# An encoder layer: gated feed-forward, attention beside cosine-sine mixing, gated feed-forward

A Trainium2 kernel in Tile, and a series of changes to it. Each change is traced through the code, then its result is given.

Each operand of a large fp32 product is split into a rounded high part and a remainder in `F32R`, and `product` adds three TensorE products into one PSUM bank. Weights arrive by DMA into `raw` tiles, and ScalarE or VectorE, or `rest_by_dma` for some low parts, write their parts into 1024-element slots of `ring`, of places lent from `at`, or of `more`. `ffn` runs its first group with plain products and the later groups with the seven half-size products of `seven`, keeping activations in the places of `at`; the mix stage between the two `ffn` calls runs named steps in the sequence of `ORDER`. `manual_schedule` covers the PE and SP engines during `ffn`, while Tile derives the waits from the tile accesses. All matmul results use eight PSUM banks of tag `bank`.

## The inputs

The reference program's inputs, by name, type and shape:

~~~text
x: float32 [1, 512, 1024]
ffn1_norm: float32 [1024]
ffn1_w_gate: float32 [1024, 2752]
ffn1_w_up: float32 [1024, 2752]
ffn1_w_down: float32 [2752, 1024]
mix_norm: float32 [1024]
w_in: float32 [1024, 1280]
fnet_w: float32 [4, 128, 128]
fnet_b: float32 [4, 128]
q_norm: float32 [64]
k_norm: float32 [64]
w_out: float32 [1024, 1024]
ffn2_norm: float32 [1024]
ffn2_w_gate: float32 [1024, 2752]
ffn2_w_up: float32 [1024, 2752]
ffn2_w_down: float32 [2752, 1024]
final_norm: float32 [1024]
~~~

## The kernel

This version passes the check below. Parts that the changes do not touch are left out, as marked.

~~~python
import concourse.bass as bass
import concourse.tile as tile
from concourse import mybir
from concourse._compat import with_exitstack
from concourse.masks import make_identity
F32 = mybir.dt.float32
F32R = mybir.dt.float32r
BF16 = mybir.dt.bfloat16
AF = mybir.ActivationFunctionType
ALU = mybir.AluOpType
AX = mybir.AxisListType
P = 128
S = 512
D = 1024
KD = D // P
F = 2752
NF = F // P
FT = F - NF * P
NC = 2 * NF + 1
HD = 64
EPS = 1e-6
WARM = 9
FURTHER = 48
FURTHER_IN = "f0", "f1", "f2", "f3"
ROOM = 64
NS = 12
GROUPS1 = ((0, "t", 1, 2), range(3, 9), range(9, 15), range(15, 21))
GROUPS2 = ((0, "t", 1), range(2, 8), range(8, 14), range(14, 21))
PLACES = 7
HALF = S // 2
USES = "a11", "a12", "s1", "s2", "s4", "s3", "a22"
PIECES = (0, 2, 2, 0, 2, 1, 1)
KH = KD // 2
SKIP = 16
LAST = 3
CUT = 1, P // 2
HI_DVE = ("f0", "f1")
SWAP_DMA = ("q1", "q2", "q3")
ORDERED = {getattr(mybir.EngineType, e) for e in ("PE", "DVE", "Activation", "Pool", "SP")}
ORDER = """
wk.r wq0.r wv.r wk.h wk.l wq0.h k.0 cos k.1 wv.h wq1.r wq0.l k.2 k.3 wv.l wq2.r k.4 k.5 k.6 k.7 k.sw k.rc k.rs
q0.0 f0.r q0.1 q0.2 q0.3 k.sq n1.c n1.m wq1.h n1.p wq1.l q0.4 q0.5 q0.6 q0.7 wq2.h q0.rc v.0 wq3.r q0.sw wq2.l
q1.0 k.pq k.s0 f2.r q0.rs q0.ah v.1 v.2 v.3 q0.sq q0.bh k.s1 k.s2 kw q0.al v.4 v.5 v.6 kp km n1.t n1.b v.7
wq3.h q0.bl pos vt wq3.l k1.2 q0.pq q1.1 q1.2 q0.s0 k1.0 k1.1 k1.3 vp q1.3 q1.4 q1.5 q1.6 q1.7 k0.0 k0.2 v0.h
k0.1 f1.r k0.3 s001 s000 q0.s1 q1.sw q0.s2 v0.l f0.h q1.sd s002 s010 m001 q1.sq q1.pq s003 q2.0 q2.1 q2.2 q2.3
m002 m010 q1.s0 e010 q2.4 q2.5 e001 q2.6 f0.l v1.h q2.7 m003 m000 e002 e003 s011 e000 t000 t001 h001 q1.rc
# ... lines 47 to 70 left out
"""
def asf(ap):
    return ap.bitcast(F32)
@with_exitstack
def encoder(ctx, tc, A, out):
    nc = tc.nc
    cp = ctx.enter_context(tc.tile_pool(name="const", bufs=1))
    wp = ctx.enter_context(tc.tile_pool(name="weights", bufs=3))
    ring = cp.tile([P, NS * KD * P + 2 * ROOM], F32R, name="ring")
    taken = []
    def room(pool, n):
        pool.tile([P, n // 4], F32, name=f"room{len(rooms)}")
        rooms.append(n)
    rooms = []
    room(cp, 192)
    tp = ctx.enter_context(tc.tile_pool(name="temps", bufs=2))
    pp = ctx.enter_context(tc.tile_pool(name="psum", bufs=8, space=bass.MemoryType.PSUM))
    def bank(name):
        return pp.tile([P, S], F32, tag="bank", name=name)
    gx = cp.tile([P, 4 * KD + KD * S], F32, name="gx")
    gains = gx[:, : 4 * KD].rearrange("p (n k) -> p n k", k=KD)
    xt = gx[:, 4 * KD :].rearrange("p (k s) -> p k s", s=S)
    x = [xt[:, k, :] for k in range(KD)]
    hh = [ring[:, k * KD * P : k * KD * P + S] for k in range(KD)]
    hl = [ring[:, k * KD * P + S : (k + 1) * KD * P] for k in range(KD)]
    def in_order():
        return tc.manual_schedule(engines={mybir.EngineType.PE, mybir.EngineType.SP})
    def run(steps):
        for _, f, a in steps:
            f(*a)
    def lows(lo, src, hi):
        nc.vector.tensor_tensor(out=lo, in0=src, in1=asf(hi), op=ALU.subtract)
    def slot_at(tile, i, rooms=0):
        o = i * KD * P + rooms * ROOM
        return tile[:, o : o + KD * P]
    slots = [slot_at(ring, i, int(i >= KD + 2)) for i in range(NS)]
    def further(tile, i, rooms=0):
        o = i * KD * P + rooms * ROOM + FURTHER
        return tuple(tile[:, o + j * KD * P : o + (j + 1) * KD * P].rearrange("p (a b) -> p a b", b=P) for j in range(2))
    plain = slots[KD:]
# ... lines 111 to 117 left out
    def raw_tile(src, name, n=KD):
        raw = wp.tile([P, KD, P], F32, tag="raw", name=f"raw_{name}")
# ... lines 120 to 124 left out
    def parts_of(n):
        return (slice(0, CUT[1]), slice(CUT[1], HALF)) if n == CUT[0] else (slice(0, HALF),)
    def weights(src, name, n=KD, raw=None, by_dma=False, skip=0):
        raw = raw or raw_tile(src, name, n)
        hi, lo = weight_slots(n, skip)
        if name in HI_DVE:
            nc.vector.tensor_copy(hi[:, :n, :], raw[:, :n, :])
        else:
            nc.scalar.copy(hi[:, :n, :], raw[:, :n, :])
        if by_dma:
            rest_by_dma(lo, hi, src)
        else:
            lows(lo[:, :n, :], raw[:, :n, :], hi[:, :n, :])
        return hi, lo
    def product(ps, whi, wlo, mhi, mlo, first, last, cut=False):
        nc.tensor.matmul(ps, whi, mhi, start=first, stop=False)
        for t in parts_of(CUT[0]) if cut else (slice(0, ps.shape[-1]),):
            nc.tensor.matmul(ps[:, t], whi, mlo[:, t], start=False, stop=False)
        nc.tensor.matmul(ps, wlo, mhi, start=False, stop=last)
    class Norm:
        def __init__(self, n):
            self.n = n
            self.acc = tp.tile([P, S], F32, tag="acc", name=f"acc{n}")
            self.r = cp.tile([P, 4], F32, name=f"r{n}")
            self.ms = cp.tile([P, 4], F32, name=f"ms{n}")
            self.rb = cp.tile([P, S], F32, tag="rb", bufs=2, name=f"rb{n}")
# ... lines 151 to 164 left out
        def square(self, k, t=slice(0, S)):
            sq = self.acc if k == 0 else tp.tile([P, S], F32, tag="sq", name=f"sq{self.n}_{k}_{t.start}")
            nc.scalar.activation(sq[:, t], x[k][:, t], AF.Square)
            return sq
        def sums(self, k):
            sq = self.square(k)
            if k:
                nc.vector.tensor_tensor(out=self.acc, in0=self.acc, in1=sq, op=ALU.add)
        def add(self, k):
            self.scale(k)
            self.sums(k)
        def column(self, parts, c0=0, c1=4):
            ps = bank(f"ss{self.n}_{c0}")
            for c in range(c0, c1):
                self.sum(ps, c, parts)
            self.mean(ps, c0, c1)
            self.power(c0, c1)
        def sum(self, ps, c, parts, first=True, last=True, **how):
            for i, p in enumerate(parts):
                nc.tensor.matmul(
# ... lines 185 to 193 left out
        def power(self, c0, c1):
            cs = slice(c0, c1)
            nc.gpsimd.tensor_tensor(out=self.r[:, cs], in0=self.ms[:, cs], in1=mhalf[:, cs], op=ALU.pow)
        def turn(self, ps, c):
            r = self.r[:, c : c + 1].to_broadcast([P, P])
            nc.tensor.transpose(ps[:, c * P : (c + 1) * P], r, ident)
        def row(self, c0=0, c1=4):
            ps = bank(f"rp{self.n}_{c0}")
            for c in range(c0, c1):
                self.turn(ps, c)
            t = slice(c0 * P, c1 * P)
            nc.scalar.copy(self.rb[:, t], ps[:, t])
            return ps
        def rows(self, c0, c1):
            pss = [bank(f"rp{self.n}_{c0}{i}") for i in range(2)]
            for ps in pss:
                for c in range(c0, c1):
                    self.turn(ps, c)
            t = slice(c0 * P, c1 * P)
            nc.scalar.copy(self.rb[:, t], pss[1][:, t])
            return pss[0]
    def ffn(norm, after, wgu, wd, wdt, groups, opening, closing):
        n_ = norm.n
        n_plain = len(groups[0])
        with tc.tile_pool(name=f"act{n_}", bufs=1) as ap, tc.tile_pool(name=f"sums{n_}", bufs=2) as sp:
            room(ap, 192)
            at = ap.tile([P, PLACES, 2, S], F32R, name=f"at{n_}")
            room(ap, 192)
            rt = ap.tile([P, 7, 2, KH, HALF], F32R, name=f"rt{n_}")
            wt, raws = [], {}
            free, where = list(range(PLACES)), {}
            def place(j):
                where[j] = free.pop(0)
                return where[j]
            own, shared = slots[:KD], slots[KD:]
            tw = [
                ring[:, 3 * i * KD * P : 3 * i * KD * P + PLACES * LAST * P]
                .rearrange("p (m c) -> p m c", c=LAST * P) for i in range(2)
            ]
            def gate(c, between={}, by_dma=False):
                whi, wlo = weights(wgu[c], f"gu{n_}_{c}", by_dma=by_dma)
                ps = bank(f"gu{n_}_{c}")
                for k in range(KD):
                    between.get(k, int)()
                    product(ps, whi[:, k, :], wlo[:, k, :], hh[k], hl[k], k == 0, k == KD - 1)
                return ps
            def tail_weights():
                raw = wp.tile([P, D], F32, tag="raw", name=f"rawt{n_}")
                nc.sync.dma_start(out=raw[0:FT], in_=wdt)
                nc.sync.dma_start(out=raw[FT:P], in_=wdt)
                thi = slot()
                plain.insert(0, plain.pop())
                nc.scalar.copy(thi, raw)
                for i in range(2):
                    c = slice(i * S, (i + 1) * S)
                    wt.append(tp.tile([P, S], F32R, tag="sq", name=f"wt{n_}_{i}"))
                    nc.scalar.copy(wt[i][0:FT], asf(thi[0:FT, c]))
                    lows(wt[i][FT:P], raw[FT:P, c], thi[FT:P, c])
            part = {n: rt[:, i] for i, n in enumerate(("b11", "b22", "b21", "t1", "t2", "t3", "t4"))}
            def operands(rp, i0, i1):
                for i in range(i0, i1):
                    b = sp.tile([P, 4, HALF], F32, tag="raw_g", name=f"b{n_}_{i}")
# ... lines 256 to 261 left out
                    t = sp.tile([P, 4, HALF], F32, tag=("s12", "s34")[i % 2], bufs=1, name=f"t{n_}_{i}")
# ... lines 263 to 280 left out
            def prepare(j):
                g = sp.tile([P, KD * P], F32, tag="raw_g", name=f"raw_g{n_}_{j}")
                u = wp.tile([P, KD * P], F32, tag="raw", name=f"raw_u{n_}_{j}")
# ... lines 284 to 286 left out
                s12 = sp.tile([P, 2 * S], F32, tag="s12", bufs=1, name=f"s12_{n_}_{j}")
                s34 = sp.tile([P, 2 * S], F32, tag="s34", bufs=1, name=f"s34_{n_}_{j}")
                w = {}
                def both(names, src):
                    hi, lo = (take() for _ in range(2))
                    nc.scalar.copy(hi, src)
# ... lines 293 to 315 left out
            def seven(js, done):
                done = [done]
                banks = {}
                count = iter(range(84 * len(js)))
                def multiply(ps, wn, on, w, first):
                    (whi, wlo), (mhi, mlo) = w[wn], (part[on][:, i] for i in range(2))
                    for i in range(KH):
# ... lines 323 to 330 left out
                def kept(ps, n, j):
                    t = sp.tile([P, HALF], F32, tag=n, name=f"{n}{n_}_{j}")
                    nc.scalar.copy(t, ps)
                    return t
                def step(j, w, n):
                    b = banks.setdefault(j, {})
                    if n == 0:
                        b["r"] = bank(f"r{n_}_{j}")[:, :HALF]
                        multiply(b["r"], "a11", "b11", w, True)
                        b["p1"] = kept(b["r"], "p1", j)
                    elif n == 1:
                        ps = bank(f"p2{n_}_{j}")[:, :HALF]
                        multiply(ps, "a12", "b21", w, True)
                        b["g"] = tp.tile([P, S], F32, tag="g", name=f"g{n_}_{j}")
                        nc.vector.tensor_tensor(out=b["g"][:, HALF:], in0=ps, in1=b["p1"], op=ALU.add)
                    elif n == 3:
                        b["q"] = bank(f"q{n_}_{j}")[:, :HALF]
                        multiply(b["q"], "s1", "t1", w, True)
                        b["p5"] = kept(b["q"], "p5", j)
                    elif n == 4:
                        multiply(b["r"], "s2", "t2", w, False)
                        b["u2"] = kept(b["r"], "u2", j)
                    elif n == 5:
                        multiply(b["q"], "s4", "b22", w, False)
                        nc.vector.tensor_tensor(out=b["g"][:, :HALF], in0=b["q"], in1=b["u2"], op=ALU.add)
                        nc.scalar.activation(b["g"], b["g"], AF.Silu)
                    elif n == 6:
                        multiply(b["r"], "s3", "t3", w, False)
                        b["u"] = tp.tile([P, S], F32, tag="u", name=f"u{n_}_{j}")
                        nc.scalar.copy(b["u"][:, :HALF], b["r"])
                        nc.vector.tensor_tensor(
                            out=b["u"][:, :HALF], in0=b["u"][:, :HALF], in1=b["p5"], op=ALU.add
                        )
                    elif n == 9:
                        multiply(b["r"], "a22", "t4", w, False)
                        u, i = b["u"], place(j)
                        h, l = at[:, i, 0], at[:, i, 1]
                        nc.scalar.copy(u[:, HALF:], b["r"])
                        nc.vector.tensor_tensor(out=u, in0=b["g"], in1=u, op=ALU.mult)
                        nc.scalar.copy(h, u)
                        lows(l, u, h)
                        del banks[j]
                for s in range(7 * len(js)):
# ... lines 374 to 381 left out
                    if i + 1 < len(js):
                        for _ in range(PIECES[n]):
                            f, *a = ahead.pop(0)
                            f(*a)
                return lambda: step(js[-1], done[-1][0], 9)
            def down(d, group, gi):
                js = [j for j in group if j != "t"]
                src, halves_ = wd[d][:, js[0] : js[-1] + 1, :], closing and gi == len(groups) - 1 and d >= KD - LAST
                raw = raws[d] = raw_tile(src, f"dn{n_}_{d}_{gi}", len(js))
                whi, wlo = weights(src, "", len(js), raw, skip=SKIP if halves_ else 0)
                if halves_:
                    token_weights(d, js)
                w = wt[d // 4][:, d % 4 * P : (d % 4 + 1) * P]
                def steps(ps, t):
                    for i, j in enumerate(group):
                        h, l = (at[:, where[j], o, t] for o in range(2))
                        first, last = i == 0, i == len(group) - 1
                        if j == "t":
                            nc.tensor.matmul(ps[:, t], w, h, start=first, stop=False)
                            nc.tensor.matmul(ps[:, t], w, l, start=False, stop=last)
                        else:
                            k = j - js[0]
                            cut = first and d == KD - LAST and t == slice(0, HALF)
                            product(ps[:, t], whi[:, k, :], wlo[:, k, :], h, l, first, last, cut)
                        yield
                return steps
            def token_weights(d, group):
                c = slice((d - KD + LAST) * P, (d - KD + LAST + 1) * P)
                hi, lo = (t[:, : len(group), c] for t in tw)
                raw = raws[d][:, : len(group)]
                nc.scalar.activation(hi, raw, AF.Copy, scale=0.5)
                nc.vector.scalar_tensor_tensor(
                    out=lo, in0=raw, scalar=0.5, in1=asf(hi), op0=ALU.mult, op1=ALU.subtract
                )
            def by_tokens(ps, c, group):
                t = slice(c * P, (c + 1) * P)
                for i in range(LAST):
                    nc.tensor.matmul(
                        ps[:, i * P : (i + 1) * P], x[KD - LAST + i][:, t], ident, is_transpose=True,
                        start=i == 0, stop=False, skip_group_check=True,
                    )
                for j in group:
                    h, l = (at[:, where[j], o, t] for o in range(2))
                    whi, wlo = (w[:, j - group[0]] for w in tw)
                    for a, b in ((h, whi), (l, whi), (h, wlo)):
                        nc.tensor.matmul(
                            ps[:, : LAST * P], a, b, start=False, stop=j == group[-1] and b is wlo, skip_group_check=True
                        )
                    yield
            def finished(c):
                return sp.tile([P, D], F32, tag="raw_g", name=f"y{c}")
            def residual(d, ps, t):
                nc.vector.scalar_tensor_tensor(
                    out=x[d][:, t], in0=ps[:, t], scalar=0.5, in1=x[d][:, t], op0=ALU.mult, op1=ALU.add
                )
            every = slice(0, S)
            for gi, group in enumerate(groups):
                last = gi == len(groups) - 1
                ahead = []
                if gi:
                    rest = seven(range(group[0] + 1, min(group[-1] + 2, NF)), ready)
                else:
                    lent = [at[:, i].rearrange("p a b -> p (a b)") for i in range(PLACES - 4, PLACES)]
                    plain.extend(lent)
                    row = []
                    pss = dict(enumerate(opening(gate, lambda: norm.column([norm.acc]), lambda: row.append(norm.row()))))
                    back(lent[:2])
                    due, parts, left = [*pss, "t"], list(range(KH)), range(2 * len(pss), 2 * n_plain)
                    pss["t"] = [gate(2 * NF)]
                    tail_weights()
                    for i, c in enumerate(left):
                        pss.setdefault(c // 2, []).append(gate(c, by_dma=i in (1,) if n_ else i > 0))
                        if due:
                            j = due.pop(0)
                            evacuate(at[:, place(j)], n_, pss[j], norm)
                        if c % 2 and c != left[-1]:
                            due.append(c // 2)
                        while len(parts) * len(left) > (len(left) - 1 - i) * KH:
# ... lines 460 to 506 left out
    def evacuate(at, n_, pss, norm):
        g = tp.tile([P, S], F32, tag="g", name=f"g{n_}p")
        u = tp.tile([P, S], F32, tag="u", name=f"u{n_}p")
# ... lines 510 to 526 left out
    raws = [wp.tile([P, 2, 4, P], F32, tag="raw", name=f"raw_first{i}") for i in range(KH)]
# ... lines 528 to 533 left out
    ones = cp.tile([P, 2], F32, name="ones")
    nc.vector.memset(ones, 1.0)
    nc.scalar.activation(cp.tile([P, 2], F32, name="table"), ones, AF.Silu)
# ... lines 537 to 547 left out
    ident = cp.tile([P, P], F32, name="ident")
    make_identity(nc, ident)
    halves = cp.tile([P, 2], F32, name="halves")
# ... lines 551 to 553 left out
    mhalf = cp.tile([P, 8], F32, name="mhalf")
    nc.vector.memset(mhalf, -0.5)
    qkg = cp.tile([P, 2], F32, name="qkg")
    fb = cp.tile([P, 4], F32, name="fb")
    def opening1(gate, column, row):
# ... lines 559 to 568 left out
        def products(k):
            hi, lo = ws[k // 2]
            passes = [(c, w, m) for w, m in ((hi, hh), (hi, hl), (lo, hh)) for c in range(4)]
            for n, (c, w, m) in enumerate(passes):
                if (k, n) == (6, 8):
                    sums()
                if (k, n) == (7, 4):
                    row()
                nc.tensor.matmul(
                    pss[c], w[:, k % 2, c], m[k], start=k == 0 and m is hh and w is hi,
                    stop=k == KD - 1 and w is lo,
                )
        ss = []
        def sums():
            ss.append(bank("ss0"))
            for c in range(4):
                n0.sum(ss[0], c, [n0.acc])
# ... lines 586 to 604 left out
        nc.sync.dma_start(out=fb, in_=A["fb"])
        return [pss[0:2], pss[2:4]]
    with in_order():
        ffn(n0, n1, A["wgu1"], A["wd1"], A["wdt1"], GROUPS1, opening1, None)
    n2 = Norm(2)
    with tc.tile_pool(name="mix", bufs=1) as mp, tc.tile_pool(name="mixt", bufs=1) as mt:
        room(mp, 192)
        more_tile = mp.tile([P, 2 * KD * P + ROOM], F32R, name="more")
        more = [slot_at(more_tile, i) for i in range(2)]
        plain.extend(more)
        def temp(name):
            return mt.tile([P, S], F32, tag="t", bufs=9, name=name)
        cos = mp.tile([P, S], F32, name="cos")
        sin = mp.tile([P, S], F32, name="sin")
        chan = mp.tile([P, 4, P], F32R, name="chan")
        both = mp.tile([P, S], F32R, name="both")
        pos = mp.tile([P, 4 * 258 + 3 * 256], F32R, name="pos")
        room(mp, 32)
        coss = [[pos[:, (2 * p + i) * 258 : (2 * p + i + 1) * 258] for i in range(2)] for p in range(2)]
        sins = [[None, pos[:, 1032:1288]], [pos[:, 1288:1544], pos[:, 1544:1800]]]
        sc = mp.tile([P, 4, 10], F32, name="sc")
        room(mp, 32)
        ops = {}
        def op(name):
            def put(f):
                assert name not in ops, name
                ops[name] = f
                return f
            return put
        spare, held = [bank(f"mix{i}") for i in range(8)], {}
        def bank_for(name, readers=1):
            held[name] = [spare.pop(0), readers]
            return held[name][0]
        def read(name):
            held[name][1] -= 1
            if not held[name][1]:
                spare.append(held.pop(name)[0])
        raws, ws = {}, {}
        def weight_ops(name, src, n=KD):
            @op(f"{name}.r")
            def _():
                raws[name] = raw_tile(src, name, n)
            @op(f"{name}.h")
            def _():
                ws[name] = hi, lo = tuple(weight_slots())
                if name in FURTHER_IN:
                    i = next(i for i, t in enumerate([slots[KD], slots[KD + 2], more[0]]) if t is plain[-2])
                    assert plain[-1] is [slots[KD + 1], slots[KD + 3], more[1]][i]
                    ws[name] = hi, lo = further(*((ring, KD, 0), (ring, KD + 2, 1), (more_tile, 0))[i])
                (nc.vector.tensor_copy if name in HI_DVE else nc.scalar.copy)(hi[:, :n, :], raws[name][:, :n, :])
            @op(f"{name}.l")
            def _():
                hi, lo = ws[name]
                lows(lo[:, :n, :], raws[name][:, :n, :], hi[:, :n, :])
        banks, rots, swaps, owns, sqs = {}, {}, {}, {}, {}
        def project_ops(c, name):
            weight_ops(f"w{name}", A["wins"][c])
            def step(k):
                if k == 0:
                    banks[name] = bank_for(name, {"v": 1, "k": 3, "q0": 3}.get(name, 2))
                whi, wlo = ws[f"w{name}"]
                product(banks[name], whi[:, k, :], wlo[:, k, :], hh[k], hl[k], k == 0, k == KD - 1)
            for k in range(KD):
                op(f"{name}.{k}")(lambda k=k: step(k))
        def rope_ops(name, g):
            by_dma = name in SWAP_DMA
            @op(f"{name}.sq")
            def _():
                sqs[name] = mt.tile([P, S], F32, tag="sqm", bufs=3, name=f"sq_{name}")
                nc.scalar.activation(sqs[name], banks[name], AF.Square)
                read(name)
            @op(f"{name}.sw")
            def _():
                swaps[name] = sw = tp.tile([P, S], F32, tag="g", name=f"sw_{name}")
                if by_dma:
                    owns[name] = mt.tile([P, S], F32, tag="own", name=f"own_{name}")
                    nc.scalar.activation(owns[name], banks[name], AF.Copy, scale=g)
                    read(name)
                    return
                for b in range(4):
                    o, i = b * 32, (b ^ 1) * 32
                    nc.scalar.activation(sw[o : o + 32], banks[name][i : i + 32], AF.Copy, scale=g[i : i + 32])
                read(name)
            if by_dma:
                @op(f"{name}.sd")
                def _():
                    for b in range(4):
                        o, i = b * 32, (b ^ 1) * 32
                        nc.sync.dma_start(out=swaps[name][o : o + 32], in_=owns[name][i : i + 32])
            @op(f"{name}.rc")
            def _():
                rots[name] = r = tp.tile([P, S], F32, tag="u", name=f"rot_{name}")
                if by_dma:
                    nc.vector.tensor_tensor(out=r, in0=owns[name], in1=cos, op=ALU.mult)
                else:
                    nc.vector.scalar_tensor_tensor(out=r, in0=banks[name], scalar=g, in1=cos, op0=ALU.mult, op1=ALU.mult)
                    read(name)
            @op(f"{name}.rs")
            def _():
                r, sw = rots[name], swaps[name]
                nc.vector.tensor_tensor(out=sw, in0=sw, in1=sin, op=ALU.mult)
                nc.vector.tensor_tensor(out=r, in0=r, in1=sw, op=ALU.add)
        def heads_ops(name, t, factor):
# ... lines 708 to 710 left out
            def _():
                banks[f"pq{name}"] = pq = bank_for(f"pq{name}")
                for c in range(4):
                    nc.tensor.matmul(
                        pq[:, 2 * c : 2 * c + 2], sqs[name][:, c * P : (c + 1) * P], halves, start=True, stop=True
                    )
            @op(f"{name}.s0")
            def _():
                pq = banks[f"pq{name}"][:, 0:8].rearrange("p (c t) -> p c t", t=2)
                nc.vector.tensor_tensor(out=v, in0=pq, in1=rx, op=ALU.mult)
                read(f"pq{name}")
                nc.vector.tensor_tensor(out=v, in0=v, in1=rx, op=ALU.mult)
                nc.vector.tensor_scalar(out=v, in0=v, scalar1=1.0 / HD, scalar2=EPS, op0=ALU.mult, op1=ALU.add)
            @op(f"{name}.s1")
            def _():
                nc.gpsimd.tensor_tensor(out=v, in0=v, in1=mhalf.rearrange("p (c t) -> p c t", t=2), op=ALU.pow)
            @op(f"{name}.s2")
            def _():
                nc.vector.scalar_tensor_tensor(out=v, in0=v, scalar=factor, in1=rx, op0=ALU.mult, op1=ALU.mult)
        qa, qb = {}, {}
        def query_ops(t):
            name = f"q{t}"
            rope_ops(name, qkg[:, 0:1])
            @op(f"{name}.ah")
            def _():
                qa[t] = mp.tile([P, S], F32R, name=f"qa{t}")
                nc.scalar.copy(qa[t][0:HD], rots[name][0:HD])
            @op(f"{name}.al")
            def _():
                lows(qa[t][HD:P], rots[name][0:HD], qa[t][0:HD])
            @op(f"{name}.bh")
            def _():
                qb[t] = mp.tile([P, S], F32R, name=f"qb{t}")
                nc.scalar.copy(qb[t][HD:P], rots[name][HD:P])
            @op(f"{name}.bl")
            def _():
                lows(qb[t][0:HD], rots[name][HD:P], qb[t][HD:P])
        kw = tp.tile([P, 4, 2, HD], F32, tag="wide", bufs=1, name="kw")
        kst = [[mp.tile([P, S], F32R, name=f"ks{v}{o}") for o in range(2)] for v in range(2)]
        def key_ops():
            @op("kw")
            def _():
                nc.vector.tensor_copy(kw, sc[:, :, 0:2].unsqueeze(3).to_broadcast([P, 4, 2, HD]))
            @op("kp")
            def _():
                banks["kp"] = kp = bank_for("kp")
                for c in range(4):
                    nc.tensor.transpose(kp[:, c * P : (c + 1) * P], kw[:, c].rearrange("p a b -> p (a b)"), ident)
            @op("km")
            def _():
                nc.vector.tensor_tensor(out=rots["k"], in0=banks["kp"], in1=rots["k"], op=ALU.mult)
                read("kp")
            for v in range(2):
                own = slice(v * HD, (v + 1) * HD)
                oth = slice((1 - v) * HD, (2 - v) * HD)
                h1, h2 = kst[v]
                op(f"k{v}.0")(lambda own=own, h1=h1: nc.scalar.copy(h1[own], rots["k"][own]))
                op(f"k{v}.1")(lambda own=own, oth=oth, h1=h1: lows(h1[oth], rots["k"][own], h1[own]))
                op(f"k{v}.2")(lambda own=own, oth=oth, h2=h2: nc.scalar.copy(h2[oth], rots["k"][own]))
                op(f"k{v}.3")(lambda own=own, h1=h1, h2=h2: lows(h2[own], rots["k"][own], h1[own]))
        vst = mp.tile([P, 2, 4, 2, HD], F32R, name="vst")
        @op("vt")
        def _():
            rots["v"] = tp.tile([P, S], F32, tag="g", name="vt")
            nc.vector.tensor_tensor(out=rots["v"], in0=banks["v"], in1=n1.rb, op=ALU.mult)
            read("v")
        @op("vp")
        def _():
            banks["vp"] = vp = bank_for("vp", 2)
            for c in range(4):
                nc.tensor.transpose(vp[:, c * P : (c + 1) * P], rots["v"][:, c * P : (c + 1) * P], ident)
        def value_ops(v):
            def own():
                return banks["vp"].rearrange("p (c v e) -> p c v e", c=4, v=2)[:, :, v, :]
            op(f"v{v}.h")(lambda: nc.scalar.copy(vst[:, v, :, 0, :], own()))
            @op(f"v{v}.l")
            def _():
                lows(vst[:, v, :, 1, :], own(), vst[:, v, :, 0, :])
                read("vp")
        for v in range(2):
            value_ops(v)
        eh, el = ([[mp.tile([P, 2, 256], F32R, name=f"e{n}{h}{i}") for i in range(2)] for h in range(2)] for n in "hl")
        for i in range(4):
            weight_ops(f"f{i}", A["winf"][i].rearrange("p a (b c) -> p (a b) c", c=P))
        weight_ops("fw", A["fw"].rearrange("p (a b) -> p a b", b=P), 4)
# ... lines 796 to 798 left out
        def fproject_ops(h, c):
# ... lines 800 to 813 left out
            if c < 2:
                @op(f"f{h}{c}.u")
                def _():
                    fes[h, c] = mt.tile([P, 256], F32, tag="fu", name=f"fu{h}{c}")
                    nc.scalar.activation(fes[h, c], banks[f"f{h}{c}"][:, 0:256], AF.Copy, scale=r)
                    read(f"f{h}{c}")
                return
            @op(f"f{h}{c}.e")
            def _():
                fes[h, c] = e = tp.tile([P, 2, 256], F32, tag="g", name=f"fe{h}{c}")
                for o, how in ((0, ALU.add), (1, ALU.subtract)):
                    nc.vector.scalar_tensor_tensor(
                        out=e[:, o], in0=banks[f"f{h}{c}"][:, 0:256], scalar=r, in1=fes[h, c - 2], op0=ALU.mult, op1=how
                    )
                read(f"f{h}{c}")
# ... lines 829 to 832 left out
        def fold_ops(t):
            @op(f"map{t}")
            def _():
                banks[f"map{t}"] = bank_for(f"map{t}")
                whi, wlo = (w[:, :4, :].rearrange("p a b -> p (a b)") for w in ws["fw"])
                product(banks[f"map{t}"], chan[:, 2 * t, :], chan[:, 2 * t + 1, :], whi, wlo, True, True)
            op(f"map{t}.h")(lambda: nc.scalar.copy(mapw[t][0], banks[f"map{t}"]))
            @op(f"map{t}.l")
            def _():
                lows(mapw[t][1], banks[f"map{t}"], mapw[t][0])
                read(f"map{t}")
        def position_ops(g):
            gs = slice(g % 2 * P, (g % 2 + 1) * P)
            dh, dl = hh[2 + g % 2], hl[2 + g % 2]
            name = f"d{g}"
            def add(w, m, t):
                ps, first = banks[name], not started
                started.append(t)
                nc.tensor.matmul(
                    ps[:, t], w, m, start=first, stop=len(started) == 12, skip_group_check=True
                )
            started = []
            def sums(o):
                if not started:
                    banks[name] = bank_for(name, 1)
                for i in range(2):
                    h, l = (e[g // 2][i][:, o, gs] for e in (eh, el))
                    t, m = (slice(256, 512), sins) if o else (slice(0, 258), coss)
                    if o and i == 0:
                        add(h, both, slice(0, S))
                        add(l, both, slice(0, S))
                    else:
                        add(h, m[0][i], t)
                        add(l, m[0][i], t)
                    add(h, m[1][i], t)
            op(f"{name}0")(lambda: sums(0))
            op(f"{name}1")(lambda: sums(1))
            op(f"{name}.h")(lambda: nc.scalar.copy(dh, banks[name]))
            @op(f"{name}.l")
            def _():
                lows(dl, banks[name], dh)
                read(name)
        fos = {}
        def channel_ops(g):
# ... lines 877 to 879 left out
            def _():
                banks[f"pc{g}"] = pc = bank_for(f"pc{g}")
                product(pc[:, 0:258], mapw[0][0][:, gs], mapw[0][1][:, gs], dh[:, 0:258], dl[:, 0:258], True, True)
            @op(f"c{g}.s")
            def _():
                banks[f"ps{g}"] = psn = bank_for(f"ps{g}")
                product(psn[:, 0:256], mapw[1][0][:, gs], mapw[1][1][:, gs], dh[:, 256:512], dl[:, 256:512], True, True)
            @op(f"c{g}.q")
            def _():
                fos[g, 0] = mt.tile([P, 256], F32, tag="fq", name=f"fq{g}")
                nc.scalar.copy(fos[g, 0], banks[f"ps{g}"][:, 0:256])
                read(f"ps{g}")
            @op(f"c{g}.o")
            def _():
                q, pc = fos[g, 0], banks[f"pc{g}"]
                fos[g, 1] = o = tp.tile([P, S], F32, tag="g", name=f"fo{g}")
                b = fb[:, g : g + 1]
                nc.vector.tensor_scalar(
                    out=o[:, 0:257:256], in0=pc[:, 0:257:256], scalar1=b, scalar2=None, op0=ALU.add
                )
                for out, how in ((o[:, 1:256], ALU.add), (o[:, 257:512], ALU.subtract)):
                    nc.vector.scalar_tensor_tensor(out=out, in0=pc[:, 1:256], scalar=b, in1=q[:, 1:256], op0=ALU.add, op1=how)
                read(f"pc{g}")
            op(f"c{g}.h")(lambda: nc.scalar.copy(mh[g], fos[g, 1]))
            op(f"c{g}.l")(lambda: lows(ml[g], fos[g, 1], mh[g]))
        prob, parts, pts, outs, pair, zs, zps, sps, mxs = {}, {}, {}, {}, {}, {}, {}, {}, {}
        def score_ops(t, b, c):
            n = f"{t}{b}{c}"
            f = sc[:, c, 2 + 2 * t + b : 3 + 2 * t + b]
            @op(f"s{n}")
            def _():
                q = (qa, qb)[b][t][:, c * P : (c + 1) * P]
                sps[n] = bank_for(f"s{n}")
                nc.tensor.matmul(sps[n], q, kst[b][0], start=True, stop=False)
                nc.tensor.matmul(sps[n], q, kst[b][1], start=False, stop=True)
            @op(f"m{n}")
            def _():
                mxs[n] = mx = tp.tile([P, 1], F32, tag="mx", bufs=8, name=f"mx{n}")
                nc.vector.tensor_reduce(out=mx, in_=sps[n], axis=AX.X, op=ALU.max, negate=True)
                nc.vector.tensor_tensor(out=mx, in0=mx, in1=f, op=ALU.mult)
            @op(f"e{n}")
            def _():
                if t not in zs:
                    zs[t] = tp.tile([P, 4, 2], F32, tag="z", bufs=2, name=f"z{t}")
                prob[t, b, c] = temp(f"e{n}")
                nc.scalar.activation(
                    prob[t, b, c], sps[n], AF.Exp, bias=mxs[n], scale=f, accum_out=zs[t][:, c, b : b + 1]
                )
                read(f"s{n}")
        def turn_ops(t, b, kc):
            n = f"{t}{b}{kc}"
            @op(f"t{n}")
            def _():
                pts[n] = bank_for(f"t{n}")
                for c in range(4):
                    nc.tensor.transpose(pts[n][:, c * P : (c + 1) * P], prob[t, b, c][:, kc * P : (kc + 1) * P], ident)
            @op(f"h{n}")
            def _():
                ph = mt.tile([P, S], F32R, tag="ph", bufs=3, name=f"ph{n}")
                nc.scalar.copy(ph, pts[n])
                parts[n] = [ph]
            @op(f"l{n}")
            def _():
                pl = mt.tile([P, S], F32R, tag="pl", bufs=3, name=f"pl{n}")
                lows(pl, pts[n], parts[n][0])
                read(f"t{n}")
                parts[n].append(pl)
        def sum_ops(t):
            @op(f"z{t}.r")
            def _():
                nc.vector.reciprocal(zs[t], zs[t])
            @op(f"z{t}.w")
            def _():
                zw = tp.tile([P, 4, 2, HD], F32, tag="wide", bufs=1, name=f"zw{t}")
                nc.gpsimd.tensor_copy(zw, zs[t].unsqueeze(3).to_broadcast([P, 4, 2, HD]))
                zs[t] = zw
            @op(f"z{t}.p")
            def _():
                zps[t] = bank_for(f"z{t}")
                for c in range(4):
                    nc.tensor.transpose(zps[t][:, c * P : (c + 1) * P], zs[t][:, c].rearrange("p a b -> p (a b)"), ident)
        def attended_ops(t, b, kc):
            n = f"{t}{b}{kc}"
            @op(f"v{n}")
            def _():
                if kc == 0:
                    outs[t, b] = bank_for(f"o{t}{b}")
                w = vst[:, b, kc].rearrange("p a e -> p (a e)")
                for i, p in enumerate(parts[n]):
                    nc.tensor.matmul(outs[t, b], w, p, start=kc == 0 and i == 0, stop=kc == 3 and i == 1)
            if kc < 3:
                return
            own = slice(b * HD, (b + 1) * HD)
            @op(f"o{t}{b}.c")
            def _():
                if t not in pair:
                    pair[t] = tp.tile([P, S], F32, tag="u", name=f"oo{t}")
                nc.scalar.copy(pair[t][own], outs[t, b][HD:P])
            @op(f"o{t}{b}.a")
            def _():
                o = pair[t][own]
                nc.vector.tensor_tensor(out=o, in0=outs[t, b][0:HD], in1=o, op=ALU.add)
                read(f"o{t}{b}")
        def result_ops(t):
            @op(f"r{t}.m")
            def _():
                nc.vector.tensor_tensor(out=pair[t], in0=zps[t], in1=pair[t], op=ALU.mult)
                read(f"z{t}")
            op(f"r{t}.h")(lambda: nc.scalar.copy(qa[t], pair[t]))
            op(f"r{t}.l")(lambda: lows(qb[t], pair[t], qa[t]))
        def output_ops(d):
            weight_ops(f"o{d}", A["wo"][d])
            name = f"y{d}"
            def step(k):
                if k == 0:
                    banks[name] = bank_for(name)
                whi, wlo = ws[f"o{d}"]
                m = (mh[k], ml[k]) if k < 4 else (qa[k - 4], qb[k - 4])
                product(banks[name], whi[:, k, :], wlo[:, k, :], *m, k == 0, k == KD - 1)
            for k in range(KD):
                op(f"{name}.{k}")(lambda k=k: step(k))
            @op(f"{name}.x")
            def _():
                nc.vector.tensor_tensor(out=x[d], in0=banks[name], in1=x[d], op=ALU.add)
                read(name)
            op(f"{name}.h")(lambda: n2.scale_high(d))
            op(f"{name}.l")(lambda: n2.scale_low(d))
            @op(f"{name}.q")
            def _():
                sqs[name] = n2.square(d)
# ... lines 1010 to 1034 left out
        def _():
            nc.sync.dma_start(out=cos, in_=A["cos"])
            nc.sync.dma_start(out=sin, in_=A["sin"])
        @op("n1.c")
        def _():
            banks["ss"] = bank_for("ss")
            for c in range(4):
                n1.sum(banks["ss"], c, [n1.acc])
        @op("n1.m")
        def _():
            n1.mean(banks["ss"], 0, 4)
            read("ss")
        op("n1.p")(lambda: n1.power(0, 4))
        @op("n1.t")
        def _():
            banks["rp"] = bank_for("rp")
            for c in range(4):
                n1.turn(banks["rp"], c)
        @op("n1.b")
        def _():
            nc.scalar.copy(n1.rb, banks["rp"])
            read("rp")
        @op("pos")
        def _():
            for t, n in ((chan, "chan"), (pos, "pos"), (both, "both")):
                nc.gpsimd.dma_start(out=t, in_=A[n])
# ... lines 1061 to 1083 left out
    def closing(downs, residual, by_tokens, finished):
        n, fewer = LAST * P, KD - LAST
        gt = tp.tile([P, S], F32, tag="wide", bufs=1, name="gt")[:, :n]
# ... lines 1087 to 1099 left out
        squares = tp.tile([P, 4, 2], F32, tag="z", bufs=2, name="squares")[:, :, 0]
        def inverse(c, ps, z=None):
            sq = tp.tile([P, S], F32, tag="sq", name=f"sqt{c}")
# ... lines 1103 to 1137 left out
        z = tp.tile([P, S], F32, tag="u", name="z3")[:, :n]
# ... lines 1139 to 1192 left out
def _layout(i):
    import numpy as np
    def first(w):
        return w[:4].reshape(4, P, KH, 2, P).transpose(2, 1, 3, 0, 4)
    def chunks(w):
        return w.reshape(KD, P, -1, P).transpose(2, 1, 0, 3)
# ... lines 1199 to 1235 left out
def kernel(**inputs):
# ... lines 1237 to 1242 left out
    aps = {
        n: nc.dram_tensor(f"in_{n}", a.shape, mybir.dt.from_np(a.dtype), kind="ExternalInput").ap()
        for n, a in arrays.items()
    }
    out = nc.dram_tensor("out_y", (2, P, KD * HALF), F32, kind="ExternalOutput").ap()
# ... lines 1248 to 1259 left out
~~~

## The check

Each version is built for the chip and then run in the instruction-level simulator with its race detector on. The run must end, and the outputs must be finite and agree with the reference within bounds. A version can fail by a data race (a PSUM bank conflict among them), a semaphore race, a deadlock, NaN or inf, wrong values, a read of memory that it has not written, or a refusal by the build. The simulator fills memory that was never written with NaN and refuses most reads of bytes that still belong to an earlier tile. Tile gives a tile its slot at its first write; tiles of one tag take their slots in the order in which the code first writes them, while other ready work may be reordered; a deadlock over slots is found when the kernel is built.

## Change 1, to the kernel above

~~~diff
--- before.py
+++ after.py
@@ -20,9 +20,10 @@
 HD = 64
 EPS = 1e-6
 WARM = 9
-FURTHER = 48
+FURTHER = 36
 FURTHER_IN = "f0", "f1", "f2", "f3"
 ROOM = 64
+FRONT, LOWER, NEAR = 16, -12, 4
 NS = 12
 GROUPS1 = ((0, "t", 1, 2), range(3, 9), range(9, 15), range(15, 21))
 GROUPS2 = ((0, "t", 1), range(2, 8), range(8, 14), range(14, 21))
@@ -31,7 +32,7 @@
 USES = "a11", "a12", "s1", "s2", "s4", "s3", "a22"
 PIECES = (0, 2, 2, 0, 2, 1, 1)
 KH = KD // 2
-SKIP = 16
+SKIP = 4
 LAST = 3
 CUT = 1, P // 2
 HI_DVE = ("f0", "f1")
@@ -136,7 +137,14 @@
         else:
             lows(lo[:, :n, :], raw[:, :n, :], hi[:, :n, :])
         return hi, lo
-    def product(ps, whi, wlo, mhi, mlo, first, last, cut=False):
+    def turned(ap):
+        return ap.rearrange("p (a b c) -> p b a c", b=4, c=4)
+    def product(ps, whi, wlo, mhi, mlo, first, last, cut=False, turn=False):
+        if turn:
+            ps, mhi, mlo = turned(ps), turned(mhi), turned(mlo)
+            for a, b in ((whi, mhi), (whi, mlo), (wlo, mhi)):
+                nc.tensor.matmul(ps, a, b, start=first and b is mhi and a is whi, stop=last and a is wlo)
+            return
         nc.tensor.matmul(ps, whi, mhi, start=first, stop=False)
         for t in parts_of(CUT[0]) if cut else (slice(0, ps.shape[-1]),):
             nc.tensor.matmul(ps[:, t], whi, mlo[:, t], start=False, stop=False)
@@ -216,9 +224,9 @@
         n_ = norm.n
         n_plain = len(groups[0])
         with tc.tile_pool(name=f"act{n_}", bufs=1) as ap, tc.tile_pool(name=f"sums{n_}", bufs=2) as sp:
-            room(ap, 192)
-            at = ap.tile([P, PLACES, 2, S], F32R, name=f"at{n_}")
-            room(ap, 192)
+            room(ap, 128)
+            acts = ap.tile([P, PLACES * 2 * S + ROOM], F32R, name=f"at{n_}")
+            at = acts[:, FRONT + LOWER : FRONT + LOWER + PLACES * 2 * S].rearrange("p (n a b) -> p n a b", a=2, b=S)
             rt = ap.tile([P, 7, 2, KH, HALF], F32R, name=f"rt{n_}")
             wt, raws = [], {}
             free, where = list(range(PLACES)), {}
@@ -235,7 +243,7 @@
                 ps = bank(f"gu{n_}_{c}")
                 for k in range(KD):
                     between.get(k, int)()
-                    product(ps, whi[:, k, :], wlo[:, k, :], hh[k], hl[k], k == 0, k == KD - 1)
+                    product(ps, whi[:, k, :], wlo[:, k, :], hh[k], hl[k], k == 0, k == KD - 1, turn=True)
                 return ps
             def tail_weights():
                 raw = wp.tile([P, D], F32, tag="raw", name=f"rawt{n_}")
@@ -396,13 +404,15 @@
                     for i, j in enumerate(group):
                         h, l = (at[:, where[j], o, t] for o in range(2))
                         first, last = i == 0, i == len(group) - 1
+                        turn = t == every
                         if j == "t":
-                            nc.tensor.matmul(ps[:, t], w, h, start=first, stop=False)
-                            nc.tensor.matmul(ps[:, t], w, l, start=False, stop=last)
+                            o, h, l = (turned(p) if turn else p for p in (ps[:, t], h, l))
+                            nc.tensor.matmul(o, w, h, start=first, stop=False)
+                            nc.tensor.matmul(o, w, l, start=False, stop=last)
                         else:
                             k = j - js[0]
                             cut = first and d == KD - LAST and t == slice(0, HALF)
-                            product(ps[:, t], whi[:, k, :], wlo[:, k, :], h, l, first, last, cut)
+                            product(ps[:, t], whi[:, k, :], wlo[:, k, :], h, l, first, last, cut, turn)
                         yield
                 return steps
             def token_weights(d, group):
@@ -441,7 +451,7 @@
                 if gi:
                     rest = seven(range(group[0] + 1, min(group[-1] + 2, NF)), ready)
                 else:
-                    lent = [at[:, i].rearrange("p a b -> p (a b)") for i in range(PLACES - 4, PLACES)]
+                    lent = [acts[:, FRONT + i * KD * P : FRONT + (i + 1) * KD * P] for i in range(PLACES - 4, PLACES)]
                     plain.extend(lent)
                     row = []
                     pss = dict(enumerate(opening(gate, lambda: norm.column([norm.acc]), lambda: row.append(norm.row()))))
@@ -575,7 +585,7 @@
                 if (k, n) == (7, 4):
                     row()
                 nc.tensor.matmul(
-                    pss[c], w[:, k % 2, c], m[k], start=k == 0 and m is hh and w is hi,
+                    turned(pss[c]), w[:, k % 2, c], turned(m[k]), start=k == 0 and m is hh and w is hi,
                     stop=k == KD - 1 and w is lo,
                 )
         ss = []
@@ -663,7 +673,7 @@
                 if k == 0:
                     banks[name] = bank_for(name, {"v": 1, "k": 3, "q0": 3}.get(name, 2))
                 whi, wlo = ws[f"w{name}"]
-                product(banks[name], whi[:, k, :], wlo[:, k, :], hh[k], hl[k], k == 0, k == KD - 1)
+                product(banks[name], whi[:, k, :], wlo[:, k, :], hh[k], hl[k], k == 0, k == KD - 1, turn=True)
             for k in range(KD):
                 op(f"{name}.{k}")(lambda k=k: step(k))
         def rope_ops(name, g):
~~~

The change issues the gate, q/k/v projection, opening and full-width down-projection matmuls through a reordered `turned` view, shifts `at` inside a padded tile `acts`, and resizes `FURTHER` and `SKIP`. Two things are to be checked: whether `turned` permutes each output and its moving operand identically within one accumulation group, and whether each `lent` slot is finished with before an overlapping place of `at` is written.

`turned` is `ap.rearrange("p (a b c) -> p b a c", b=4, c=4)`, so 512 columns become 4 by 32 by 4 and column 16a + 4b + c is visited at (b, a, c). The `turn` branch applies it to `ps`, `mhi` and `mlo`, `opening1` to `pss[c]` and `m[k]`, and the `"t"` pair to `ps[:, t]`, `h` and `l`. Each moving column lands in the PSUM column of its own number, so readers find it in place. In the `turn` branch `start` can hold only for the first pair, `stop` only for the `wlo` pair.

Lent slot i is `acts` elements 1024i + 16 to 1024i + 1040, and place i begins at 1024i + 4. A slot touches its own place and 12 elements of the next, or of the padding for slot 6. In the kernel above slot i is exactly place i, so its code order already ends the slot's weight reads before place i is written. `free.pop(0)` first hands out place i + 1 later still, and Tile tracks both uses in one tile.

The pool keeps its size: 128 + 28928 bytes equals 192 + 28672 + 192. A `further` pair, now 36 elements in instead of 48, still ends within the 64 elements of room after its two slots.

Verdict: it passes the check.

Result: the version passed the check.

## Change 2, on top of change 1

This one passes the check and is taken as given; later changes start from it.

~~~diff
--- before.py
+++ after.py
@@ -24,6 +24,7 @@
 FURTHER_IN = "f0", "f1", "f2", "f3"
 ROOM = 64
 FRONT, LOWER, NEAR = 16, -12, 4
+ASIDE = 40
 NS = 12
 GROUPS1 = ((0, "t", 1, 2), range(3, 9), range(9, 15), range(15, 21))
 GROUPS2 = ((0, "t", 1), range(2, 8), range(8, 14), range(14, 21))
@@ -77,7 +78,8 @@
     nc = tc.nc
     cp = ctx.enter_context(tc.tile_pool(name="const", bufs=1))
     wp = ctx.enter_context(tc.tile_pool(name="weights", bufs=3))
-    ring = cp.tile([P, NS * KD * P + 2 * ROOM], F32R, name="ring")
+    whole = cp.tile([P, FRONT + NS * KD * P + 2 * ROOM], F32R, name="ring")
+    ring = whole[:, FRONT:]
     taken = []
     def room(pool, n):
         pool.tile([P, n // 4], F32, name=f"room{len(rooms)}")
@@ -92,8 +94,9 @@
     gains = gx[:, : 4 * KD].rearrange("p (n k) -> p n k", k=KD)
     xt = gx[:, 4 * KD :].rearrange("p (k s) -> p k s", s=S)
     x = [xt[:, k, :] for k in range(KD)]
-    hh = [ring[:, k * KD * P : k * KD * P + S] for k in range(KD)]
-    hl = [ring[:, k * KD * P + S : (k + 1) * KD * P] for k in range(KD)]
+    hh, hl = (
+        [whole[:, k * KD * P + o * S + NEAR : k * KD * P + (o + 1) * S + NEAR] for k in range(KD)] for o in range(2)
+    )
     def in_order():
         return tc.manual_schedule(engines={mybir.EngineType.PE, mybir.EngineType.SP})
     def run(steps):
@@ -235,7 +238,7 @@
                 return where[j]
             own, shared = slots[:KD], slots[KD:]
             tw = [
-                ring[:, 3 * i * KD * P : 3 * i * KD * P + PLACES * LAST * P]
+                ring[:, 3 * i * KD * P + ASIDE : 3 * i * KD * P + ASIDE + PLACES * LAST * P]
                 .rearrange("p (m c) -> p m c", c=LAST * P) for i in range(2)
             ]
             def gate(c, between={}, by_dma=False):
@@ -435,7 +438,8 @@
                     whi, wlo = (w[:, j - group[0]] for w in tw)
                     for a, b in ((h, whi), (l, whi), (h, wlo)):
                         nc.tensor.matmul(
-                            ps[:, : LAST * P], a, b, start=False, stop=j == group[-1] and b is wlo, skip_group_check=True
+                            turned(ps[:, : LAST * P]), a, turned(b), start=False, stop=j == group[-1] and b is wlo,
+                            skip_group_check=True,
                         )
                     yield
             def finished(c):
@@ -618,7 +622,15 @@
         ffn(n0, n1, A["wgu1"], A["wd1"], A["wdt1"], GROUPS1, opening1, None)
     n2 = Norm(2)
     with tc.tile_pool(name="mix", bufs=1) as mp, tc.tile_pool(name="mixt", bufs=1) as mt:
-        room(mp, 192)
+        room(mp, 96)
+        kst = [[mp.tile([P, S], F32R, name=f"ks{v}{o}") for o in range(2)] for v in range(2)]
+        both = mp.tile([P, S], F32R, name="both")
+        pos = mp.tile([P, 4 * 258 + 3 * 256], F32R, name="pos")
+        near = mp.tile([P, 18 * S + 2 * NEAR], F32R, name="near")
+        part = [near[:, NEAR + i * S : NEAR + (i + 1) * S] for i in range(16)]
+        eh, el = ([[part[4 * n + 2 * h + i].rearrange("p (a b) -> p a b", a=2) for i in range(2)] for h in range(2)] for n in range(2))
+        vst = near[:, NEAR + 16 * S : NEAR + 18 * S].rearrange("p (v c o e) -> p v c o e", v=2, c=4, o=2)
+        room(mp, 32)
         more_tile = mp.tile([P, 2 * KD * P + ROOM], F32R, name="more")
         more = [slot_at(more_tile, i) for i in range(2)]
         plain.extend(more)
@@ -627,13 +639,9 @@
         cos = mp.tile([P, S], F32, name="cos")
         sin = mp.tile([P, S], F32, name="sin")
         chan = mp.tile([P, 4, P], F32R, name="chan")
-        both = mp.tile([P, S], F32R, name="both")
-        pos = mp.tile([P, 4 * 258 + 3 * 256], F32R, name="pos")
-        room(mp, 32)
         coss = [[pos[:, (2 * p + i) * 258 : (2 * p + i + 1) * 258] for i in range(2)] for p in range(2)]
         sins = [[None, pos[:, 1032:1288]], [pos[:, 1288:1544], pos[:, 1544:1800]]]
         sc = mp.tile([P, 4, 10], F32, name="sc")
-        room(mp, 32)
         ops = {}
         def op(name):
             def put(f):
@@ -743,20 +751,19 @@
             rope_ops(name, qkg[:, 0:1])
             @op(f"{name}.ah")
             def _():
-                qa[t] = mp.tile([P, S], F32R, name=f"qa{t}")
+                qa[t] = part[8 + t]
                 nc.scalar.copy(qa[t][0:HD], rots[name][0:HD])
             @op(f"{name}.al")
             def _():
                 lows(qa[t][HD:P], rots[name][0:HD], qa[t][0:HD])
             @op(f"{name}.bh")
             def _():
-                qb[t] = mp.tile([P, S], F32R, name=f"qb{t}")
+                qb[t] = part[12 + t]
                 nc.scalar.copy(qb[t][HD:P], rots[name][HD:P])
             @op(f"{name}.bl")
             def _():
                 lows(qb[t][0:HD], rots[name][HD:P], qb[t][HD:P])
         kw = tp.tile([P, 4, 2, HD], F32, tag="wide", bufs=1, name="kw")
-        kst = [[mp.tile([P, S], F32R, name=f"ks{v}{o}") for o in range(2)] for v in range(2)]
         def key_ops():
             @op("kw")
             def _():
@@ -778,7 +785,6 @@
                 op(f"k{v}.1")(lambda own=own, oth=oth, h1=h1: lows(h1[oth], rots["k"][own], h1[own]))
                 op(f"k{v}.2")(lambda own=own, oth=oth, h2=h2: nc.scalar.copy(h2[oth], rots["k"][own]))
                 op(f"k{v}.3")(lambda own=own, h1=h1, h2=h2: lows(h2[own], rots["k"][own], h1[own]))
-        vst = mp.tile([P, 2, 4, 2, HD], F32R, name="vst")
         @op("vt")
         def _():
             rots["v"] = tp.tile([P, S], F32, tag="g", name="vt")
@@ -799,7 +805,6 @@
                 read("vp")
         for v in range(2):
             value_ops(v)
-        eh, el = ([[mp.tile([P, 2, 256], F32R, name=f"e{n}{h}{i}") for i in range(2)] for h in range(2)] for n in "hl")
         for i in range(4):
             weight_ops(f"f{i}", A["winf"][i].rearrange("p a (b c) -> p (a b) c", c=P))
         weight_ops("fw", A["fw"].rearrange("p (a b) -> p a b", b=P), 4)
@@ -855,11 +860,11 @@
             gs = slice(g % 2 * P, (g % 2 + 1) * P)
             dh, dl = hh[2 + g % 2], hl[2 + g % 2]
             name = f"d{g}"
-            def add(w, m, t):
+            def add(w, m, t, order=lambda ps: ps):
                 ps, first = banks[name], not started
                 started.append(t)
                 nc.tensor.matmul(
-                    ps[:, t], w, m, start=first, stop=len(started) == 12, skip_group_check=True
+                    order(ps[:, t]), w, m, start=first, stop=len(started) == 12, skip_group_check=True
                 )
             started = []
             def sums(o):
~~~

## Change 3, on top of change 2

~~~diff
--- before.py
+++ after.py
@@ -415,7 +415,7 @@
                         else:
                             k = j - js[0]
                             cut = first and d == KD - LAST and t == slice(0, HALF)
-                            product(ps[:, t], whi[:, k, :], wlo[:, k, :], h, l, first, last, cut, turn)
+                            product(ps[:, t], whi[:, k, :], wlo[:, k, :], h, l, first, last, cut)
                         yield
                 return steps
             def token_weights(d, group):
@@ -438,8 +438,7 @@
                     whi, wlo = (w[:, j - group[0]] for w in tw)
                     for a, b in ((h, whi), (l, whi), (h, wlo)):
                         nc.tensor.matmul(
-                            turned(ps[:, : LAST * P]), a, turned(b), start=False, stop=j == group[-1] and b is wlo,
-                            skip_group_check=True,
+                            ps[:, : LAST * P], a, b, start=False, stop=j == group[-1] and b is wlo, skip_group_check=True
                         )
                     yield
             def finished(c):
@@ -455,7 +454,7 @@
                 if gi:
                     rest = seven(range(group[0] + 1, min(group[-1] + 2, NF)), ready)
                 else:
-                    lent = [acts[:, FRONT + i * KD * P : FRONT + (i + 1) * KD * P] for i in range(PLACES - 4, PLACES)]
+                    lent = [at[:, i].rearrange("p a b -> p (a b)") for i in range(PLACES - 4, PLACES)]
                     plain.extend(lent)
                     row = []
                     pss = dict(enumerate(opening(gate, lambda: norm.column([norm.acc]), lambda: row.append(norm.row()))))
@@ -874,8 +873,8 @@
                     h, l = (e[g // 2][i][:, o, gs] for e in (eh, el))
                     t, m = (slice(256, 512), sins) if o else (slice(0, 258), coss)
                     if o and i == 0:
-                        add(h, both, slice(0, S))
-                        add(l, both, slice(0, S))
+                        add(h, turned(both), slice(0, S), turned)
+                        add(l, turned(both), slice(0, S), turned)
                     else:
                         add(h, m[0][i], t)
                         add(l, m[0][i], t)
@@ -925,8 +924,8 @@
             def _():
                 q = (qa, qb)[b][t][:, c * P : (c + 1) * P]
                 sps[n] = bank_for(f"s{n}")
-                nc.tensor.matmul(sps[n], q, kst[b][0], start=True, stop=False)
-                nc.tensor.matmul(sps[n], q, kst[b][1], start=False, stop=True)
+                nc.tensor.matmul(turned(sps[n]), q, turned(kst[b][0]), start=True, stop=False)
+                nc.tensor.matmul(turned(sps[n]), q, turned(kst[b][1]), start=False, stop=True)
             @op(f"m{n}")
             def _():
                 mxs[n] = mx = tp.tile([P, 1], F32, tag="mx", bufs=8, name=f"mx{n}")
@@ -981,7 +980,7 @@
                     outs[t, b] = bank_for(f"o{t}{b}")
                 w = vst[:, b, kc].rearrange("p a e -> p (a e)")
                 for i, p in enumerate(parts[n]):
-                    nc.tensor.matmul(outs[t, b], w, p, start=kc == 0 and i == 0, stop=kc == 3 and i == 1)
+                    nc.tensor.matmul(turned(outs[t, b]), w, turned(p), start=kc == 0 and i == 0, stop=kc == 3 and i == 1)
             if kc < 3:
                 return
             own = slice(b * HD, (b + 1) * HD)
@@ -1010,7 +1009,7 @@
                     banks[name] = bank_for(name)
                 whi, wlo = ws[f"o{d}"]
                 m = (mh[k], ml[k]) if k < 4 else (qa[k - 4], qb[k - 4])
-                product(banks[name], whi[:, k, :], wlo[:, k, :], *m, k == 0, k == KD - 1)
+                product(banks[name], whi[:, k, :], wlo[:, k, :], *m, k == 0, k == KD - 1, turn=True)
             for k in range(KD):
                 op(f"{name}.{k}")(lambda k=k: step(k))
             @op(f"{name}.x")
~~~

The change turns the `both`, score, attended and output products, removes turning from the `by_tokens` and non-tail `down` products, and takes `lent` from `at[:, i]` again. Two things are to be checked: whether every turned product reorders its bank and its moving operand alike, and whether each `lent` slot is released, its weights read, before `evacuate` or `seven` writes the place of `at` it covers.

The score pair wraps `sps[n]` and both `kst[b]` tiles, the attended matmul wraps `outs[t, b]` and `p`, the output step passes `turn=True`, and `add` gets `turned(both)` with `order` set to `turned`. All are 512 columns wide, and column 16a + 4b + c is visited at the same step on both sides, so it keeps its number. In `down` the `"t"` pair may stay turned while `product` runs straight, as the two turned `add` calls may beside the straight ones. The Trainium skill's page "PSUM — Partial Sum Buffer" has a matmul add or overwrite element by element, so the mixture sums the same columns. The `start` in `down` belongs to the group's first entry, never `"t"`. `by_tokens` drops the view from bank and operand together.

Slot i is now elements 1024i + 4 to 1024i + 1028 of `acts`, exactly place i. In the version it starts from, slot i spans 1012 elements of place i and 12 of the next (of the padding for slot 6), so its code order already ends the slot's weight reads before place i is written. The list keeps its four slots in order, and `back(lent[:2])` still precedes every `place(j)`. The 12 elements gained belong to place i itself.

Verdict: it passes the check.

Result: the version passed the check.

## Change 4, on top of change 2

~~~diff
--- before.py
+++ after.py
@@ -874,8 +874,8 @@
                     h, l = (e[g // 2][i][:, o, gs] for e in (eh, el))
                     t, m = (slice(256, 512), sins) if o else (slice(0, 258), coss)
                     if o and i == 0:
-                        add(h, both, slice(0, S))
-                        add(l, both, slice(0, S))
+                        add(h, turned(both), slice(0, S), turned)
+                        add(l, turned(both), slice(0, S), turned)
                     else:
                         add(h, m[0][i], t)
                         add(l, m[0][i], t)
@@ -925,8 +925,8 @@
             def _():
                 q = (qa, qb)[b][t][:, c * P : (c + 1) * P]
                 sps[n] = bank_for(f"s{n}")
-                nc.tensor.matmul(sps[n], q, kst[b][0], start=True, stop=False)
-                nc.tensor.matmul(sps[n], q, kst[b][1], start=False, stop=True)
+                nc.tensor.matmul(turned(sps[n]), q, turned(kst[b][0]), start=True, stop=False)
+                nc.tensor.matmul(turned(sps[n]), q, turned(kst[b][1]), start=False, stop=True)
             @op(f"m{n}")
             def _():
                 mxs[n] = mx = tp.tile([P, 1], F32, tag="mx", bufs=8, name=f"mx{n}")
@@ -981,7 +981,7 @@
                     outs[t, b] = bank_for(f"o{t}{b}")
                 w = vst[:, b, kc].rearrange("p a e -> p (a e)")
                 for i, p in enumerate(parts[n]):
-                    nc.tensor.matmul(outs[t, b], w, p, start=kc == 0 and i == 0, stop=kc == 3 and i == 1)
+                    nc.tensor.matmul(turned(outs[t, b]), w, turned(p), start=kc == 0 and i == 0, stop=kc == 3 and i == 1)
             if kc < 3:
                 return
             own = slice(b * HD, (b + 1) * HD)
@@ -1010,7 +1010,7 @@
                     banks[name] = bank_for(name)
                 whi, wlo = ws[f"o{d}"]
                 m = (mh[k], ml[k]) if k < 4 else (qa[k - 4], qb[k - 4])
-                product(banks[name], whi[:, k, :], wlo[:, k, :], *m, k == 0, k == KD - 1)
+                product(banks[name], whi[:, k, :], wlo[:, k, :], *m, k == 0, k == KD - 1, turn=True)
             for k in range(KD):
                 op(f"{name}.{k}")(lambda k=k: step(k))
             @op(f"{name}.x")
~~~

The change issues the `both` sums, the score products, the attended products and the output projections through `turned` views of the bank and of the moving operand. Two things are to be checked: whether `mh`, `ml`, `qa`, `qb`, `kst` and the `parts` tiles all have the shape and width that `turned` splits, and whether turned and unturned matmuls into `banks[name]` address the same columns.

`turned` splits a width into a by 4 by 4, so it needs a multiple of 16. `part` cuts `near` into pieces of `S`, and `qa[t]` and `qb[t]` are pieces 8 to 15. `kst`, `both`, `ph` and `pl` are declared `[P, S]`. `mh[g]` is the target of `nc.scalar.copy(mh[g], fos[g, 1])` and `ml[g]` that of `lows`, whose source is the `[P, S]` tile `fo`. Every bank is `[P, S]` too, so each view is 4 by 32 by 4 on both sides.

In `position_ops`, `sums(0)` and `sums(1)` make six `add` calls each; two of the twelve are turned, over `slice(0, S)`. Column 16a + 4b + c of `both` goes to column 16a + 4b + c of the bank, which is where the straight calls over 0 to 257 and 256 to 511 add. Only the first call has `start=first` true. The Trainium skill's page "PSUM — Partial Sum Buffer" states that `first_mm` clears the whole bank's bits on the quadrants written, and that later matmuls add or overwrite element by element, so their column order does not matter.

The score, attended and output groups are turned throughout with one `start` each, and their readers see unpermuted columns.

Verdict: it passes the check.

Result: the version passed the check.
